# Hybrid gated linear attention and delta-rule layer with product-key expert feed-forward

A Trainium2 kernel in Tile, and a series of changes to it. Each change is traced through the code, then its result is given.

The kernel projects token tiles frame by frame in `project`, splitting fp32 operands into `F32R` high and low parts after the first frame, and parks the results in DRAM tiles such as `d_sm` and `d_cv`. A step loop over the tiles weaves generators together: `gdn_free` and `gla` for the current tile, `gdn_state` for the previous one, the next frame's `project`, and `routing` of finished tiles. `route` and `select` pick 16 experts per head; tiles in `DENSE` go through a gate matrix and dense matmuls, while the others gather rows with indirect DMAs in `u_phase`, `v_phase` and `v_slots`. Pools give each tag a fixed number of slots, and a tile waits at its first write until a slot of its tag is released. Semaphore waits between engines and DMA queues are derived from the tiles that each instruction reads and writes.

## The inputs

The reference program's inputs, by name, type and shape:

~~~text
x_prompt: float32 [1, 1024, 1024]
x_sample: float32 [1, 32, 1024]
state_gla: float32 [1, 1, 4, 64, 128]
state_gdn: float32 [1, 1, 4, 128, 128]
state_gdn_conv: float32 [1, 1, 3, 1536]
norm_mix_w: float32 [1, 1024]
w_in: float32 [1, 1024, 3608]
gla_w_gk2: float32 [1, 16, 256]
gla_b_gk: float32 [1, 256]
gla_norm_w: float32 [1, 128]
gdn_conv_w: float32 [1, 4, 1536]
gdn_a_log: float32 [1, 4]
gdn_dt_bias: float32 [1, 4]
gdn_norm_w: float32 [1, 128]
w_out: float32 [1, 1024, 1024]
norm_ffn_w: float32 [1, 1024]
peer_wq: float32 [1, 1024, 2048]
peer_k1: float32 [1, 8, 128, 128]
peer_k2: float32 [1, 8, 128, 128]
peer_u: float32 [1, 16384, 1024]
peer_v: float32 [1, 16384, 1024]
norm_final_w: float32 [1024]
~~~

## The kernel

This version passes the check below. Parts that the changes do not touch are left out, as marked.

~~~python
from contextlib import ExitStack
from itertools import chain
import numpy as np
import concourse.bass as bass
import concourse.tile as tile
from concourse import mybir
from concourse._compat import with_exitstack
from concourse.masks import make_identity
F32 = mybir.dt.float32
F32R = mybir.dt.float32r
I32 = mybir.dt.int32
U32 = mybir.dt.uint32
U8 = mybir.dt.uint8
U16 = mybir.dt.uint16
BF16 = mybir.dt.bfloat16
AF = mybir.ActivationFunctionType
ALU = mybir.AluOpType
AX = mybir.AxisListType
P = 128
D = 1024
KB = D // P
SEQ = 1024
DEC = 32
NT = SEQ // P
NTOK = SEQ + DEC
TILES = list(range(NT)) + ["S"]
EPS = 1e-6
NEG = -3.0e38
TOPK = 16
NCAND = 50
LENS = [16, 8, 5, 4, 3, 2, 2, 2]
OFFS = [0, 16, 24, 29, 33, 36, 38, 40, 42, 43, 44, 45, 46, 47, 48, 49]
PROJ = [[0], [1, 2, "S"], [3, 4, 5], [6, 7]]
GROUPS = [[0], [1, "S"], [2, 3], [4, 5], [6, 7]]
DENSE = [2, 3, 4, 5, "S"]
HALVES = [9, 8]
CB = 4
BY_SLOT = [1, 6, 7]
POOLED = [0, 1, 6, 7]
OB = 2
SB = {"s_w2k_128": 9, "s_w1k_256": 4, "s_w1k_64": 6, "s_qh": 2}
COMING = {1: [0], 2: [1, 2], 3: [3, 4]}
SCALL = 1
CP = 2
BGN = [0, 0, 14, 14, 14, 14, 14, 14, 14]
GMN = 1
GORD = [2, 3, "S", 4, 5]
GN = 3
WB = 2
WS = 0
UB = 3
VB = 5
NG = NT + 1 - len(DENSE)
WDB = 3
EARLY = [0]
SHARED = []
SH = 4
SP0 = 2
W2 = 10
TM = 4
GT = 32
def bc(ap, shape):
    return ap.to_broadcast(shape)
@with_exitstack
def layer_kernel(ctx: ExitStack, tc: tile.TileContext, A: dict):
    nc = tc.nc
    mm = nc.tensor.matmul
    const = ctx.enter_context(tc.tile_pool(name="const", bufs=1))
    dram = ctx.enter_context(tc.tile_pool(name="dram", bufs=1, space=bass.MemoryType.DRAM))
    psum = ctx.enter_context(tc.tile_pool(name="psum", bufs=1, space=bass.MemoryType.PSUM))
    gs = ctx.enter_context(tc.tile_pool(name="gs", bufs=1, side="right"))
    rctx = ExitStack()
    rt = rctx.enter_context(tc.tile_pool(name="rt", bufs=1))
    mctx = ExitStack()
    mc = mctx.enter_context(tc.tile_pool(name="mc", bufs=1))
    mx = mctx.enter_context(tc.tile_pool(name="mx", bufs=1))
    nbank = [0]
    def bank(name, stream=None):
        if stream is None:
            nbank[0] += 1
            stream = ("rt", "gla", "rt", "gla", "gdA", "gdB")[nbank[0] % 6]
        return psum.tile([P, 512], F32, name=name, tag=stream, bufs=1 if stream in ("gdA", "gdB") else 2)
    def mixer_tables():
        tc.keep_in_program_order(nc.scalar.preload_act_table_set("natural_log_exp_and_others"))
    mixer_tables()
    ident = const.tile([P, P], F32, name="ident")
    make_identity(nc, ident)
    ones = const.tile([P, P], F32, name="ones")
    nc.gpsimd.memset(ones, 1.0)
    eps = const.tile([P, 1], F32, name="eps")
    nc.vector.memset(eps, EPS)
    tri = mc.tile([P, P], F32, name="tri")
# ... lines 93 to 95 left out
    stc = mc.tile([P, P], F32, name="stc")
# ... lines 97 to 99 left out
    iota128 = const.tile([P, P], F32, name="iota128")
    nc.gpsimd.iota(iota128, pattern=[[1, P]], base=0, channel_multiplier=0,
                   allow_small_or_imprecise_dtypes=True)
    offs = const.tile([P, 15], F32, name="offs")
    for q in range(15):
        nc.gpsimd.memset(offs[:, q:q + 1], float(OFFS[q + 1]))
    noffs = const.tile([P, 15], F32, name="noffs")
    nc.vector.tensor_scalar(noffs, offs, -1.0, 1.0, op0=ALU.mult, op1=ALU.add)
    def row_bcast(name, src, n, pool):
        t = pool.tile([P, n], F32, name=name)
        nc.sync.dma_start(t, bass.AP(tensor=src.tensor, offset=src.offset, ap=[[0, P], [1, n]]))
        return t
    def ntok(t):
        return DEC if t == "S" else P
    xres, h2d, xdram = {}, {}, {}
    MD = sum(ntok(t) for t in DENSE)
    dcol = {t: i * P for i, t in enumerate(DENSE)}
    h2Td = dram.tile([P, KB, MD], F32, name="h2Td")
    where, d_sm, d_qk, d_cv, d_tm = {}, [], [], [], []
    for g, ts in enumerate(PROJ):
        for i, t in enumerate(ts):
            where[t] = g, i
        n = i * P + ntok(t)
        d_sm.append(dram.tile([64, n], F32, name=f"d_sm{g}"))
        d_qk.append(dram.tile([P, 4, n], F32, name=f"d_qk{g}"))
        d_cv.append(dram.tile([P, 12, n], F32, name=f"d_cv{g}"))
        d_tm.append(dram.tile([3, n, 512], F32, name=f"d_tm{g}"))
    gd = dram.tile([P, P // CB, MD // GT, CB * GT], F32, name="gd")
    def rms_scale(x, n, pool):
        ss = pool.tile([P, 1], F32, name="rs_ss", bufs=3)
        if pool.name == "rt":
            junk = rt.tile([P, D], BF16, name="rs_junk", tag="T")
        elif pool.name == "dv":
            junk = dn.tile([P, D], BF16, name="rs_junk", tag="w", bufs=2)
        else:
            junk = gp.tile([P, D], F32, name="rs_junk", tag="vg", bufs=VB)
        nc.scalar.activation(junk[:n], x, AF.Square, accum_out=ss[:n])
        return inverse_rms(ss, n, pool)
    def inverse_rms(ss, n, pool):
        r = pool.tile([P, 1], F32, name="rs_r", bufs=3)
        nc.scalar.activation(r[:n], ss[:n], AF.Ln, bias=eps[:n], scale=1.0 / D)
        nc.scalar.activation(r[:n], r[:n], AF.Exp, scale=-0.5)
        return r
    def transpose_rows(dst, off, src, n, halves=(0, 1), stream=None):
        for half in halves:
            p = bank("ptr", stream)
            for j in range(4):
                b = (half * 4 + j if len(halves) == 2 else j) * P
                nc.tensor.transpose(p[:, j * P:j * P + n], src[:n, b:b + P],
                                    ident[:n, :n])
            nc.scalar.copy(dst[:, half * 4:half * 4 + 4, off:off + n],
                           p.rearrange("p (j t) -> p j t", j=4)[:, :, :n])
    def col(t):
        return SEQ if t == "S" else t * P
    def split(hi, lo, x):
        nc.scalar.copy(hi, x)
        nc.vector.tensor_tensor(lo, x, hi.bitcast(F32), op=ALU.subtract)
        return hi, lo
    def mm3(out, a, b, first, last, **kw):
        mm(out, a[0], b[0], start=first, stop=False, **kw)
        mm(out, a[1], b[0], start=False, stop=False, **kw)
        mm(out, a[0], b[1], start=False, stop=last, **kw)
    aA, egA, nrA = [], [], []
    for g, ts in enumerate(PROJ):
        aA.append(mc.tile([P, len(ts), 4], F32, name=f"aA{g}"))
        egA.append(mc.tile([P, len(ts), 12], F32, name=f"egA{g}"))
        nrA.append(mc.tile([P, len(ts), 20], F32, name=f"nrA{g}"))
    def pieces(g):
        ts = PROJ[g]
        nf = sum(t != "S" for t in ts)
        return [(0, nf, P)] + [(nf, nf + 1, DEC)] * (nf < len(ts))
    def frame_gates(g, p1, smT, dtb, nexa):
        ni = len(PROJ[g])
        a, eg = aA[g], egA[g]
        sm = p1.tile([P, ni, 8], F32, name="sm")
        if len(pieces(g)) > 1:
            nc.vector.memset(sm, 0.0)
        p = bank("psm", "rt")
        for i0, i1, n in pieces(g):
            for i in range(i0, i1):
                nc.tensor.transpose(p[:n, i * 64:(i + 1) * 64], smT[:64, i * P:i * P + n], ident[:64, :64])
            nc.scalar.copy(sm[:n, i0:i1, :],
                           p[:n, 64 * i0:64 * i1].rearrange("p (i c) -> p i c", c=64)[:, :, 36:44])
        S3 = [P, ni, 4]
        x = p1.tile(S3, F32, name="gx")
        nc.vector.tensor_tensor(x, sm[:, :, 0:4], bc(dtb[:, None, :], S3), op=ALU.add)
        e = p1.tile(S3, F32, name="ge")
        nc.vector.scalar_tensor_tensor(e, x, -1.0, x, op0=ALU.mult, op1=ALU.min)
        nc.scalar.activation(e, e, AF.Exp)
        ib = p1.tile(S3, F32, name="ib")
        nc.scalar.activation(ib, sm[:, :, 4:8], AF.Exp, scale=-1.0)
        nc.scalar.activation(e, e, AF.Ln, bias=ones[:, 0:1])
        nc.vector.scalar_tensor_tensor(e, x, 0.0, e, op0=ALU.max, op1=ALU.add)
        nc.vector.tensor_tensor(a, e, bc(nexa[:, None, :], S3), op=ALU.mult)
        nc.vector.tensor_scalar(ib, ib, 1.0, None, op0=ALU.add)
        pG = bank("pdg", "rt")
        for j, m in enumerate((tri, stc, ones)):
            for i0, i1, n in pieces(g):
                o, w = (j * ni + i0) * 4, (i1 - i0) * 4
                r = P if j == 2 else n
                mm(pG[:r, o:o + w], m[:n, :r], a[:n, i0:i1, :], start=True, stop=True)
                nc.scalar.activation(eg[:r, i0:i1, 4 * j:4 * j + 4],
                                     pG[:r, o:o + w].rearrange("p (i h) -> p i h", h=4), AF.Exp)
        return ib
    def frame_norms(g, p1, ss, ib):
# ... lines 205 to 208 left out
        ln = p1.tile([P, ni, 8], F32, name="lnn")
# ... lines 210 to 218 left out
    def project(g):
        tiles = PROJ[g]
        ni = len(tiles)
        N = (ni - 1) * P + ntok(tiles[-1])
        first, last = g == 0, g == len(PROJ) - 1
        sample = tiles[-1] == "S"
        streams = ("pv", "pv", "gla", "gla", "rt", "gdA", "gdB") if first else ("pv",)
        turn = [0]
        def pbank(name):
            turn[0] += 1
            return bank(name, streams[turn[0] % len(streams)])
        xin = []
        for t in tiles:
            x = rt.tile([P, D], F32, name="x", tag="wqb", bufs=4)
            nc.sync.dma_start(x[:ntok(t)], A["xs"] if t == "S" else A["xp"][t * P:(t + 1) * P, :])
            xin.append(x)
            if t == tiles[0]:
                nmix = rt.tile([P, D], F32, name="nmix", tag="wqb", bufs=4)
                nc.sync.dma_start(nmix, bass.AP(tensor=A["nmix"].tensor, offset=A["nmix"].offset, ap=[[0, P], [1, D]]))
        if first:
            hs = [p1.tile([P, KB, P], F32, name="h", tag="hh")]
        else:
            hs = [p1.tile([P, KB, 3 * P], F32R, name=nm) for nm in ("hh", "hl")]
        def chunk(src):
            if first:
                w = p1.tile(list(src.shape), F32, name="w", tag=("wh", "wl")[turn[0] % 2], bufs=WB)
                nc.sync.dma_start(w, src)
                return w,
            w = p1.tile(list(src.shape), F32, name="w", bufs=WS) if WS else rt.tile(list(src.shape), F32, name="w", tag="wqb", bufs=4)
            nc.sync.dma_start(w, src)
            wh = p1.tile(list(src.shape), F32R, name="wh", tag="wh", bufs=WB)
            wl = p1.tile(list(src.shape), F32R, name="wl", tag="wl", bufs=WB)
            return split(wh, wl, w)
        for i, t in enumerate(tiles):
            n, x = ntok(t), xin[i]
            ss = p1.tile([P, 1], F32, name="ss", bufs=2)
            junk = rt.tile([P, D], BF16, name="rs_junk", tag="T")
            nc.scalar.activation(junk[:n], x[:n], AF.Square, accum_out=ss[:n])
            nc.scalar.activation(ss[:n], ss[:n], AF.Ln, bias=eps[:n], scale=1.0 / D)
            nc.scalar.activation(ss[:n], ss[:n], AF.Exp, scale=-0.5)
            nc.vector.scalar_tensor_tensor(x[:n], x[:n], ss[:n], nmix[:n], op0=ALU.mult, op1=ALU.mult)
            for half in range(2):
                p = pbank("ptr")
                for j in range(4):
                    b = (half * 4 + j) * P
                    nc.tensor.transpose(p[:, j * P:j * P + n], x[:n, b:b + P], ident[:n, :n])
                ks = slice(half * 4, half * 4 + 4)
                p = p.rearrange("p (j t) -> p j t", j=4)[:, :, :n]
                if first:
                    nc.scalar.copy(hs[0][:, ks], p)
                else:
                    split(*[h[:, ks, i * P:i * P + n] for h in hs], p)
            yield None
        def by_channel(src):
            p = pbank("pcm")
            for kh in range(2):
                w = chunk(src[kh])
                for a, b in [(w[0], h) for h in hs] + [(x, hs[0]) for x in w[1:]]:
                    for k in range(4):
                        mm(p[:, :N], a[:, k], b[:, kh * 4 + k, :N], start=b is hs[0] and a is w[0] and kh + k == 0,
                           stop=a is w[-1] and b is hs[0] and kh * 4 + k == KB - 1)
            return p
        def row_tile():
            return p1.tile([P, 3 * P], F32, name="row", bufs=2)
        if first:
            cw = pk["cw"] = p1.tile([P, 12, 4], F32, name="cw")
            nc.sync.dma_start(cw, A["convw"])
            pk["gw"] = p1.tile([P, 2, P], F32, name="gw")
            for i, nm in enumerate(("glanw", "gdnnw")):
                nc.sync.dma_start(pk["gw"][:, i, :],
                                    bass.AP(tensor=A[nm].tensor, offset=A[nm].offset, ap=[[0, P], [1, P]]))
            pk["hist"] = p1.tile([P, 12, 3], F32, name="hist")
            nc.vector.memset(pk["hist"], 0.0)
            pk["tails"] = p1.tile([P, 12, 3], F32, name="tails")
            nc.sync.dma_start(pk["tails"], A["sconv"])
            pk["dtb"] = row_bcast("dtb", A["dtb"], 4, p1)
            nexa = pk["nexa"] = row_bcast("nexa", A["alog"], 4, p1)
            nc.scalar.activation(nexa, nexa, AF.Exp)
            nc.vector.tensor_scalar(nexa, nexa, -1.0, None, op0=ALU.mult)
        cw, gw, hist, tails = pk["cw"], pk["gw"], pk["hist"], pk["tails"]
        p = by_channel(A["win_s"])
        row = row_tile()
        nc.scalar.copy(row[:64, :N], p[:64, :N])
        nc.sync.dma_start(d_sm[g], row[:64, :N])
        ib = frame_gates(g, p1, row, pk["dtb"], pk["nexa"])
        yield None
        ss = p1.tile([P, ni, 8], F32, name="ssn")
        if sample:
            nc.vector.memset(ss, 1.0)
        sqs = []
        def norms():
            b, sq = sqs.pop(0)
            pn = bank("pn", "rt")
            for i, t in enumerate(tiles):
                n, o = ntok(t), i * P + (3 if t == "S" else 0)
                mm(pn[:n, i:i + 1], sq[:, o:o + n], ones[:, 0:1], start=True, stop=True)
            for i0, i1, n in pieces(g):
                nc.scalar.copy(ss[:n, i0:i1, b], pn[:n, i0:i1])
            if b == 7:
                frame_norms(g, p1, ss, ib)
        for u in range(16):
# ... lines 320 to 330 left out
            L = N + 3 if sample else N
            ci = p1.tile([P, 3 * P + 3], F32, name="ci", bufs=1)
            nc.vector.tensor_copy(ci[:, 0:3], hist[:, b, :])
            nc.scalar.copy(ci[:, 3:3 + nf], p[:, :nf])
            nc.vector.tensor_copy(hist[:, b, :], ci[:, nf:nf + 3])
            if sample:
                nc.vector.tensor_copy(ci[:, nf + 3:nf + 6], tails[:, b, :])
                nc.scalar.copy(ci[:, nf + 6:L + 3], p[:, nf:N])
                nc.vector.tensor_copy(tails[:, b, :], ci[:, L:L + 3])
            nb = 3 if first else 1
            if b % nb == 0:
                rows = row_tile()[:, :nb * L].rearrange("p (b x) -> p b x", b=nb)
            row = rows[:, b % nb]
            nc.scalar.activation(row, ci[:, 0:L], AF.Copy, scale=cw[:, b, 0:1])
            for i in range(1, 4):
                nc.vector.scalar_tensor_tensor(row, ci[:, i:i + L], cw[:, b, i:i + 1], row,
                                               op0=ALU.mult, op1=ALU.add)
            if b % nb < nb - 1:
                yield None
                continue
            nc.scalar.activation(rows, rows, AF.Silu)
            mixer_tables()
            b -= nb - 1
            if b < 8:
                sq = p1.tile([P, 3 * P], F32, name="sq", bufs=1)[:, :nb * L].rearrange("p (b x) -> p b x", b=nb)
                nc.scalar.activation(sq, rows, AF.Square)
                sqs.extend((b + i, sq[:, i]) for i in range(min(nb, 8 - b)))
            nc.sync.dma_start(d_cv[g][:, b:b + nb, 0:nf], rows[:, :, 0:nf])
            if sample:
                nc.sync.dma_start(d_cv[g][:, b:b + nb, nf:], rows[:, :, nf + 3:L])
            yield None
        for u in range(6):
# ... lines 363 to 365 left out
            for kh in range(4):
                w = chunk(A["win_t"][u, kh])
                for ws, hw in [(w[0], hs)] + [(x, hs[:1]) for x in w[1:]]:
                    for i, t in enumerate(tiles):
                        n = ntok(t)
                        for k in range(2):
                            for h in hw:
                                mm(ps[i][:n], h[:, kh * 2 + k, i * P:i * P + n], ws[:, k],
                                   start=kh == 0 and k == 0 and ws is w[0] and h is hs[0] and i % 2 == 0,
                                   stop=ws is w[-1] and kh * 2 + k == KB - 1, skip_group_check=True)
                yield None
            os = []
            for i, t in enumerate(tiles):
                n = ntok(t)
                o = p1.tile([P, 256], F32, name="o", bufs=OB)
                nc.scalar.activation(o[:n], ps[i][:n], AF.Silu if c else AF.Copy)
                os.append(o)
            if c:
                mixer_tables()
# ... lines 385 to 395 left out
    def inputs(t):
        n = ntok(t)
        g, c0 = where[t][0], where[t][1] * P
        sml = mtile(t, [64, n], "sml", bufs=2)
        nc.sync.dma_start(sml, d_sm[g][:, c0:c0 + n])
        nc.vector.memset(sml[32:33], 1.0)
        qk = mtile(t, [P, 4, n], "qk", bufs=2)
        nc.sync.dma_start(qk, d_qk[g][:, :, c0:c0 + n])
        cv = mtile(t, [P, 12, n], "cv", bufs=2)
        nc.sync.dma_start(cv, d_cv[g][:, :, c0:c0 + n])
        mixT[t] = rt.tile([P, KB, n], F32, name="mixT", tag="mixS" if t == "S" else "mixT", bufs=1 if t == "S" else 3)
        return gdn_free(t, cv), gla(t, qk, sml[:33])
    def by_token(t, c):
        n = ntok(t)
        g, c0 = where[t][0], where[t][1] * P
        x = mx.tile([P, 512], F32, name=f"tm{c}", tag="tm", bufs=TM)
        nc.sync.dma_start(x[:n], d_tm[g][c, c0:c0 + n, :])
        return x
    def mtile(t, shape, name, tag=None, bufs=1):
        if t != "S":
            return mx.tile(shape, F32, name=name, tag=tag or name, bufs=bufs)
        tag = "s_" + (f"{tag}_{int(np.prod(shape[1:]))}" if tag in ("w1k", "w2k") else name)
        return sp.tile(shape, F32, name=name, tag=tag, bufs=SB.get(tag, 1))
    def out_proj(tiles):
        for t in tiles:
            xres[t] = rt.tile([P, D], F32, name="xr", bufs=2)
            nc.sync.dma_start(xres[t][:ntok(t)], A["xs"] if t == "S" else A["xp"][t * P:(t + 1) * P, :])
        for half in range(8):
            w = rt.tile([P, KB, P], F32, name="wch", tag="wqb", bufs=4)
# ... lines 425 to 433 left out
        for t in tiles:
            n = ntok(t)
            xdram[t] = dram.tile([n, D], F32, name=f"xd_{t}")
            nc.sync.dma_start(xdram[t], xres[t][:n])
    def route(tiles):
        offs = {}
        N = 0
# ... lines 441 to 443 left out
        h2T = rt.tile([P, KB, N], F32, name="h2T", bufs=1)
        nffn = rt.tile([P, D], F32, name="nffn", tag="wqb", bufs=4)
        nc.sync.dma_start(nffn, bass.AP(tensor=A["nffn"].tensor, offset=A["nffn"].offset, ap=[[0, P], [1, D]]))
        for t in tiles:
            n = ntok(t)
            r = rms_scale(xres[t][:n], n, rt)
            h2 = xres[t]
            nc.vector.scalar_tensor_tensor(h2[:n], h2[:n], r[:n], nffn[:n], op0=ALU.mult, op1=ALU.mult)
            transpose_rows(h2T, offs[t], h2, n, stream="rt")
            if t in DENSE:
                nc.sync.dma_start(h2Td[:, :, dcol[t]:dcol[t] + n], h2T[:, :, offs[t]:offs[t] + n])
            else:
                h2d[t] = dram.tile([n, D], F32, name=f"h2d_{t}")
                nc.sync.dma_start(h2d[t], h2[:n])
        vt = {t: rt.tile([P, 16, 16], F32, name="vt", bufs=2) for t in tiles}
        it = {t: rt.tile([P, 16, 16], U16, name="it", bufs=2) for t in tiles}
        for b in range(16):
            w = rt.tile([P, KB + 1, P], F32, name="wqb", tag="wqb", bufs=4)
            nc.sync.dma_start(w, A["wq"][b])
            p = bank("pq", "rt")
            for kb in range(KB):
                mm(p[:, :N], w[:, kb, :], h2T[:, kb, :], start=(kb == 0), stop=(kb == KB - 1))
            qb = rt.tile([P, N], F32, name="qb", bufs=2)
            nc.scalar.copy(qb, p[:, :N])
# ... lines 468 to 471 left out
            for i, t in enumerate(tiles):
                n = ntok(t)
                sc = rt.tile([P, P], F32, name="sc", bufs=2)
                nc.scalar.copy(sc[:n], ps[:n, i * P:(i + 1) * P])
                sc2 = rt.tile([P, P], F32, name="sc2", bufs=2)
# ... lines 477 to 487 left out
    def routing(tiles):
        yield from out_proj(tiles)
        yield from route(tiles)
    def gla(t, qk, glrT):
        n = ntok(t)
        st = "rt" if t == "S" else "gla"
        gv, g1 = by_token(t, 0), by_token(t, 1)
        if t == "S":
            S = mtile(t, [P, 2, P], "s1_S", tag="w1k", bufs=8)
            nc.sync.dma_start(S, A["sgla"].rearrange("(c two) d e -> (two d) c e", two=2))
        else:
            S = S1["P"]
        px = bank("pgx", st)
        mm(px[:n, :256], glrT, gk2, start=True, stop=True)
        xg = mtile(t, [P, 256], "xg", tag="w1k", bufs=8)
        nc.scalar.copy(xg[:n], px[:n, :256])
        la = mtile(t, [P, 256], "la", tag="w1k", bufs=8)
        nc.vector.scalar_tensor_tensor(la[:n], xg[:n], -1.0, xg[:n], op0=ALU.mult, op1=ALU.min)
# ... lines 506 to 511 left out
        G = mtile(t, [P, 2, n], "G", tag="w1k", bufs=8)
# ... lines 513 to 528 left out
        for lv in range(-1, n.bit_length() - 1):
            if lv < 0:
                qh, kh = qk[:, 0:2], qk[:, 2:4]
            else:
                s = 1 << lv
                E = mtile(t, [P, 2, n], "E", tag="w1k", bufs=8)
# ... lines 535 to 568 left out
        mix = head_norm(n, oh, None, g1, sp.tile([P, 512], F32, name="s_mix") if t == "S" else None)
# ... lines 570 to 578 left out
        if t == "S":
            nc.sync.dma_start(A["o_gla_s"].rearrange("(c two) d e -> (two d) c e", two=2), S)
        transpose_rows(mixT[t], 0, mix, n, halves=[0], stream=st)
    def head_norm(n, o, rq, gate, mix=None):
        which = "A" if rq is None else "B"
        if mix is None:
            mix = mx.tile([P, 512], F32, name="mix")
        ss = mx.tile([P, 4], F32, name="hn_ss" + which, bufs=1)
        junk = mx.tile([P, P], F32, name="hn_junk" + which)
        for h in range(4):
            nc.scalar.activation(junk[:n], o[h], AF.Square, accum_out=ss[:n, h:h + 1])
        if rq is not None:
            nc.vector.tensor_tensor(ss[:n], ss[:n], rq[:n, 4:8], op=ALU.mult)
        nc.scalar.activation(ss[:n], ss[:n], AF.Ln, bias=eps[:n], scale=1.0 / 128)
        nc.scalar.activation(ss[:n], ss[:n], AF.Exp, scale=-0.5)
        if rq is not None:
            nc.vector.tensor_tensor(ss[:n], ss[:n], rq[:n, 0:4], op=ALU.mult)
        for h in range(4):
            nc.vector.scalar_tensor_tensor(mix[:n, h * P:(h + 1) * P], o[h],
                                           ss[:n, h:h + 1], gate[:n, h * P:(h + 1) * P],
                                           op0=ALU.mult, op1=ALU.mult)
        return mix
    def gdn_free(t, cv):
# ... lines 602 to 619 left out
        LT = mtile(t, [P, 4, n], "LT", tag="w2k", bufs=W2)
# ... lines 621 to 627 left out
        QK = mtile(t, [P, 4, n], "QK", tag="w2k", bufs=W2)
        nc.vector.tensor_tensor(QK[:n], pq[:n, :4 * n].rearrange("p (h t) -> p h t", h=4), dec[:n], op=ALU.mult)
        def v3(p):
            return p[:n, :4 * n].rearrange("p (h t) -> p h t", h=4)
        X = mtile(t, [P, 4, n], "X", tag="w2k", bufs=W2)
        XT = mtile(t, [P, 4, n], "XT", tag="w2k", bufs=W2)
        idb = bc(ident[:n, None, :n], [n, 4, n])
        nlv = n.bit_length() - 1
        for lv in range(nlv):
            if lv == 0:
                ML = mtile(t, [P, 4, n], "ML", tag="w2k", bufs=W2)
# ... lines 639 to 652 left out
            def blk(x, half):
                return x.rearrange("p (b x) -> p b x", x=2 * s)[:, :, half * s:(half + 1) * s]
            def upd(x, p, half):
                xv = x[:n].rearrange("p h (b x) -> p (h b) x", x=2 * s)[:, :, half * s:(half + 1) * s]
                nc.vector.tensor_tensor(xv, xv, p[:n, :2 * n].rearrange("p (c x) -> p c x", x=s), op=ALU.subtract)
# ... lines 658 to 671 left out
    def gdn_state(t):
        n = ntok(t)
        if t == "S":
            S = mx.tile([P, 4, P], F32, name="s2_S", tag="w2k", bufs=W2)
            nc.sync.dma_start(S, A["sgdn"].rearrange("h d e -> d h e"))
        else:
            S = S2["P"]
# ... lines 679 to 681 left out
        nbr2 = nr[:, 16:20]
        pk = bank("pdk", "gdB")
        for h in range(4):
            nc.tensor.transpose(pk[:n, h * P:(h + 1) * P], cv[:, 4 + h, :], ident)
        kt = mx.tile(H4, F32, name="kt", tag="w2k", bufs=W2)
# ... lines 687 to 691 left out
        vy = mx.tile(H4, F32, name="vy", tag="w2k", bufs=W2)
# ... lines 693 to 706 left out
        z = mx.tile(H4, F32, name="z", tag="w2k", bufs=W2)
        nc.vector.tensor_tensor(z[:n], py[:n].rearrange("p (h d) -> p h d", h=4), bc(nbr2[:n, :, None], [n, 4, P]),
                                op=ALU.mult)
        zd = mx.tile(H4, F32, name="zd", tag="w2k", bufs=W2)
# ... lines 711 to 715 left out
        o = mx.tile([P, 512], F32, name="od", tag="w2k", bufs=W2)
# ... lines 717 to 732 left out
        if t == "S":
            nc.sync.dma_start(A["o_gdn_s"].rearrange("h d e -> d h e"), S)
# ... lines 735 to 737 left out
    def select(t, vt, it, h0=0, h1=8):
        n, H = ntok(t), h1 - h0
        hs = slice(h0, h1)
        v4 = vt.rearrange("p (h two) k -> p h two k", two=2)[:n, hs]
        i4 = it.rearrange("p (h two) k -> p h two k", two=2)[:n, hs]
        ca = rt.tile([P, 8, NCAND], F32, name="ca")
# ... lines 744 to 748 left out
        scv = rt.tile([P, 8, 16], F32, name="scv")
        pos = rt.tile([P, 8, 16], U16, name="pos")
        yield None
        for h in range(H):
            ca2 = rt.tile([P, NCAND], F32, name="ca2", bufs=2)
# ... lines 754 to 761 left out
        posf = rt.tile([P, 8, 16], F32, name="posf")[:n, :H]
        nc.vector.tensor_copy(posf, pos[:n, :H])
        S3 = [n, H, 16]
        M = rt.tile([P, 15, P], U8, name="M")[:n, :, :H * 16]
# ... lines 766 to 769 left out
        if h0 == 0:
            pool = rt if t in DENSE else gs
            picked[t] = [rt.tile([P, P], U16, name="i1", bufs=len(DENSE)), rt.tile([P, P], U16, name="i2", bufs=len(DENSE)),
                         pool.tile([P, P], F32, name="gate", bufs=len(DENSE) if t in DENSE else NG)]
        i1, i2, g3 = [x.rearrange("p (h k) -> p h k", h=8)[:n, hs] for x in picked[t][:3]]
        nc.scalar.copy(i1, bc(i4[:, :, 0, 0:1], S3))
        base = rt.tile([P, 8, 16], F32, name="base")[:n, :H]
# ... lines 777 to 784 left out
        q2 = rt.tile([P, 8, 16], U16, name="q2")[:n, :H]
        nc.vector.scalar_tensor_tensor(q2, posf, float(OFFS[8]), base, op0=ALU.is_lt, op1=ALU.mult)
        T = rt.tile([P, 8, 16, 8], U16, name="T")[:n, :H]
        nc.scalar.copy(T, bc(i4[:, :, 1, None, 0:8], [n, H, 16, 8]))
        for w in (8, 4, 2, 1):
            bit = rt.tile([P, 8, 16], U16, name="bit", bufs=2)[:n, :H]
# ... lines 791 to 799 left out
        gsum = rt.tile([P, 8], F32, name="gsum")[:n, :H]
# ... lines 801 to 806 left out
    def selecting(wait=False):
        while chosen or (wait and running[0]):
            if chosen:
                yield from select(*chosen.pop(0))
            else:
                yield None
    def mark_end():
        running[0] = False
        yield None
    def gate_matrix(t):
        i1, i2, gate = sel[t]
        n = ntok(t)
        ff = gx.tile([P, 2, P], F32, name="ff")
# ... lines 820 to 824 left out
        fw = gx.tile([P, 3, P], F32, name="gmf")
        nc.scalar.copy(fw[:, :, :n], p[:, :3 * n].rearrange("p (a t) -> p a t", a=3))
        f1, f2, gT = [fw[:, i, :] for i in range(3)]
        for ch in range(n // GT):
            st = gx.tile([P, P, GT], F32, name="gst", bufs=2)
            for q in range(GT // 4):
                t0 = ch * GT + q * 4
                Aq = gx.tile([P, 4, P], F32, name="gA", tag="gab", bufs=6)
                Bq = gx.tile([P, 4, P], F32, name="gB", tag="gab", bufs=6)
# ... lines 834 to 837 left out
                for j in range(4):
                    nc.scalar.activation(Aq[:, j, :], Aq[:, j, :], AF.Copy, scale=gT[:, t0 + j:t0 + j + 1])
                pm = bank("pgm", ("gla", "gdA", "gla", "gdB")[q % 4])
                for j in range(4):
                    mm(pm[:, j * P:(j + 1) * P], Aq[:, j, :], Bq[:, j, :], start=True, stop=True)
                nc.scalar.copy(st[:, :, q * 4:q * 4 + 4].rearrange("p i t -> p t i"),
                               pm.rearrange("p (t i) -> p t i", t=4))
                yield None
            nc.sync.dma_start(gd[:, :, dcol[t] // GT + ch, :], st.rearrange("p (g c) t -> p g (c t)", c=CB))
    def dense_in():
        M = MD
        hl = dn.tile([P, KB, M], F32R, name="hl")
        hh = dn.tile([P, KB, M], F32R, name="hh")
        hp = []
        for kb in range(KB):
            hx = dn.tile([P, M], F32, name="hx", tag="w", bufs=2)
            nc.sync.dma_start(hx, h2Td[:, kb, :])
            hp.append(split(hh[:, kb, :], hl[:, kb, :], hx))
        return hp
    def dense(hp):
        M = MD
        MF = M - DEC
        DQ = D // 4
        whole = DENSE[:-1]
        acc = [dv.tile([P, D], F32, name=f"acc{t}") for t in whole]
        accS = dv.tile([P, DQ], F32, name="accS")
        pS = bank("pS", "gdB")
        vrows = A["v"].rearrange("(a b) d -> b a d", b=P)
        for j in range(P // CB):
            G = dv.tile([P, M // GT, CB, GT], F32, name="G", bufs=2)
# ... lines 868 to 870 left out
            for b in range(CB):
                blk = j * CB + b
                ux = dv.tile([P, KB, P], F32, name="ux", tag="vx", bufs=4)
                nc.sync.dma_start(ux, A["ut"][blk])
                uh = dv.tile([P, KB, P], F32R, name="uh", bufs=2)
                ul = dv.tile([P, KB, P], F32R, name="ul", bufs=2)
                u = split(uh, ul, ux)
                w = dn.tile([P, M], F32, name="w", bufs=2)
# ... lines 879 to 893 left out
                wh = dv.tile([P, MF], F32R, name="wh", bufs=CB)
                wl = dv.tile([P, MF], F32R, name="wl", bufs=CB)
                ws.append(split(wh, wl, w[:, :MF]))
                vx = dv.tile([P, D], F32, name="vx", tag="vx", bufs=4)
                nc.sync.dma_start(vx, vrows[blk])
                vh = dv.tile([P, D], F32R, name="vh", bufs=CB)
                vl = dv.tile([P, D], F32R, name="vl", bufs=CB)
# ... lines 901 to 917 left out
        nf = dv.tile([P, D], F32, name="nfD", tag="vx", bufs=4)
        load_nfin(nf)
        def whole_norm(ti):
            final_norm(acc[ti], dv, nf)
            nc.sync.dma_start(A["yp"][whole[ti] * P:(whole[ti] + 1) * P, :], acc[ti])
        def short_norm():
            sq = dn.tile([P, 2, P], F32, name="sq", tag="w", bufs=2)
            nc.vector.tensor_tensor(accS, accS, pS[:, :DQ], op=ALU.add)
            ss = dv.tile([P, 1], F32, name="rs_ss", bufs=3)
            nc.scalar.activation(sq.rearrange("p a b -> p (a b)"), accS, AF.Square, accum_out=ss)
            part = sq[:, 0, :DEC]
            nc.vector.tensor_reduce(out=part, in_=ident.rearrange("p (c t) -> p t c", c=4), axis=AX.X, op=ALU.add)
            fold = sq[:, 1, :]
            nc.vector.tensor_copy(fold.rearrange("p (c t) -> p c t", c=4), bc(part[:, None, :], [P, 4, DEC]))
            pn = bank("pn", "gdA")
            mm(pn[:, 0:1], fold, ss, start=True, stop=True)
            r = inverse_rms(pn[:, 0:1], P, dv)
            nfS = dn.tile([P, DQ], F32, name="nfS", tag="w", bufs=2)
            for c in range(4):
                nc.sync.dma_start(nfS[c * DEC:(c + 1) * DEC], bass.AP(
                    tensor=A["nfin"].tensor, offset=A["nfin"].offset + c * DQ, ap=[[0, DEC], [1, DQ]]))
            nc.vector.scalar_tensor_tensor(accS, accS, r, nfS, op0=ALU.mult, op1=ALU.mult)
            for c in range(4):
                nc.sync.dma_start(A["ys"][:, c * DQ:(c + 1) * DQ], accS[c * DEC:(c + 1) * DEC, :])
# ... lines 942 to 945 left out
    def load_nfin(dst):
        nc.sync.dma_start(dst, bass.AP(tensor=A["nfin"].tensor, offset=A["nfin"].offset, ap=[[0, P], [1, D]]))
    def final_norm(x, pool, nf):
        r = rms_scale(x, P, pool)
        nc.vector.scalar_tensor_tensor(x, x, r, nf, op0=ALU.mult, op1=ALU.mult)
    def idx_of(ap):
        return bass.IndirectOffsetOnAxis(ap=ap, axis=0)
    def row_numbers(t, hs):
        if hs.start == 0:
            picked[t] += [rt.tile([P, P], F32, name="ef"), gs.tile([P, P], I32, name="ei", bufs=NG)]
        i1, i2, _, ef, ei = [x[:, hs.start * 16:hs.stop * 16] for x in picked[t]]
        nc.vector.scalar_tensor_tensor(ef, i1, 128.0, i2, op0=ALU.mult, op1=ALU.add)
        nc.vector.tensor_copy(ei, ef)
    def prepare_rows(t):
        _, _, gate, ef, ei = picked[t]
        if t in BY_SLOT:
            return ei, None, gate
        eiT = gs.tile([P, P], I32, name="eiT", bufs=NG - len(BY_SLOT))
        pe = bank("pe", "rt")
        nc.tensor.transpose(pe[:, :P], ef, ident)
        nc.vector.tensor_copy(eiT, pe[:, :P])
        return ei, eiT, gate
    def u_phase(t, ei, eiT, gate):
        act = gs.tile([P, P], F32, name="act", bufs=2)
        h2 = ge.tile([P, D], F32, name="h2", bufs=1)
        nc.sync.dma_start(h2, h2d[t])
        yield None
        for k in range(P):
            e = t == 0 or k % 4 < 3
            g = (ge if e else gp).tile([P, D], F32, name="ug", bufs=UB if e else 1)
# ... lines 976 to 983 left out
        with tc.high_priority():
# ... lines 985 to 989 left out
            if t not in BY_SLOT:
                wT = gs.tile([P, P], F32, name="wT", bufs=2)
# ... lines 992 to 995 left out
    def v_phase(t):
# ... lines 997 to 999 left out
        for r in range(32):
            wd = gp.tile([P, 4, 32], F32, name="wd", bufs=WDB)
# ... lines 1002 to 1004 left out
            for c in range(4):
                tok = c * 32 + r
                g = gp.tile([P, D], F32, name="vg", bufs=VB)
# ... lines 1008 to 1016 left out
        x = gp.tile([P, D], F32, name="xf", tag="vg", bufs=VB)
# ... lines 1018 to 1021 left out
        nf = gp.tile([P, D], F32, name="nf", tag="vg", bufs=VB)
        load_nfin(nf)
        final_norm(x, gp, nf)
        nc.sync.dma_start(A["yp"][t * P:(t + 1) * P, :], x)
    def v_slots(t, more):
        _, _, ei, act = ready[t]
        x = gp.tile([P, D], F32, name="xf", tag="vg", bufs=VB)
        nc.sync.dma_start(x, xdram[t])
        for k in range(P):
            if more and k % 8 >= 4:
                g = ge.tile([P, D], F32, name="ug", bufs=UB) if k % 8 < 7 else gp.tile([P, D], F32, name="ug", bufs=1)
            else:
                g = gp.tile([P, D], F32, name="vg", bufs=VB)
            nc.gpsimd.indirect_dma_start(out=g, out_offset=None, in_=A["v"], in_offset=idx_of(ei[:, k:k + 1]))
            if t in SHARED and k % SH == SH - 1:
                nc.scalar.activation(g, g, AF.Copy, scale=act[:, k:k + 1])
                if k == SH - 1:
                    y = g
                else:
                    nc.gpsimd.tensor_tensor(y, y, g, op=ALU.add)
            else:
                nc.vector.scalar_tensor_tensor(x, g, act[:, k:k + 1], x, op0=ALU.mult, op1=ALU.add)
            yield None
        if t in SHARED:
            nc.vector.tensor_tensor(x, x, y, op=ALU.add)
        nf = gp.tile([P, D], F32, name="nf", tag="vg", bufs=VB)
        load_nfin(nf)
        final_norm(x, gp, nf)
        nc.sync.dma_start(A["yp"][t * P:(t + 1) * P, :], x)
    def urgent(gen):
        while True:
            with tc.high_priority():
                if next(gen, 0) == 0:
                    return
            yield None
    def some(gen, n, pace=1):
        while n is None or n > 0:
            for _ in range(pace):
                if next(gen, 0) == 0:
                    return
            n = n and n - 1
            yield None
    def values(t, more):
        return v_slots(t, more) if t in BY_SLOT else urgent(v_phase(t))
    def weave(*gens):
        gens = [g for g in gens if g is not None]
        while gens:
            for g in list(gens):
                if next(g, 0) == 0:
                    gens.remove(g)
    ready = {}
    p1ctx = ExitStack()
    p1 = p1ctx.enter_context(tc.tile_pool(name="p1", bufs=1))
    spctx = ExitStack()
    sp = spctx.enter_context(tc.tile_pool(name="sp", bufs=1, side="right"))
    weave(project(0))
    lmt = mc.tile([P, 7, P], BF16, name="lmt")
    lm0 = mc.tile([P, P], F32, name="lm0")
    lmw = mc.tile([P, P], F32, name="lmw", tag="eps2")
    lmu = mc.tile([P, 8, P], U8, name="lmu")
# ... lines 1082 to 1099 left out
    gk2 = mc.tile([33, 256], F32, name="gk2")
    nc.vector.memset(gk2, 0.0)
    nc.sync.dma_start(gk2[:16], A["gk2"])
    nc.sync.dma_start(gk2[32:33], A["bgk"])
    S1, S2 = {}, {}
    S1["P"] = mc.tile([P, 2, P], F32, name="s1_P")
    S2["P"] = mc.tile([P, 4, P], F32, name="s2_P")
    nc.gpsimd.memset(S1["P"], 0.0)
    nc.gpsimd.memset(S2["P"], 0.0)
    sel, picked, mixT = {}, {}, {}
    gdn_pending = {}
    behind, chosen = iter(()), []
    coming = {k: project(g) for g, ks in COMING.items() for k in ks[:1]}
    for g, ks in COMING.items():
        for k in ks[1:]:
            coming[k] = coming[ks[0]]
    for k in range(NT + 1):
        parts = [selecting(), some(behind, BGN[k])]
        if k in coming:
            last = coming[k] is not coming.get(k + 1)
            parts.append(some(coming[k], None if last else 13, 1 if not last else CP))
        if k:
            parts.append(gdn_state(k - 1) if k != SCALL + 1 else chain(gdn_state(k - 1), gdn_state("S")))
        if k < NT:
            parts += inputs(k)
        if k == SCALL:
            parts += inputs("S")
        weave(*parts)
        if k == SCALL + 1:
            spctx.close()
            ge = ctx.enter_context(tc.tile_pool(name="ge", bufs=1, side="right", reuse_waits="tile"))
        if k in coming and last and k + 1 not in coming:
            p1ctx.close()
            gp = ctx.enter_context(tc.tile_pool(name="gp", bufs=1, side="right", reuse_waits="tile"))
        for g in GROUPS:
            if k and max(t for t in g if t != "S") == k - 1:
                if g is GROUPS[0]:
                    with tc.high_priority():
                        weave(routing(g))
                        weave(selecting())
                else:
                    behind = chain(behind, routing(g))
    nc.sync.dma_start(A["o_gla_p"].rearrange("(c two) d e -> (two d) c e", two=2), S1["P"])
    nc.sync.dma_start(A["o_gdn_p"].rearrange("h d e -> d h e"), S2["P"])
    mctx.close()
    gx = rctx.enter_context(tc.tile_pool(name="gx", bufs=1, reuse_waits="tile"))
    dn = ctx.enter_context(tc.tile_pool(name="dn", bufs=1, side="right", reuse_waits="tile"))
    running = [True]
    gms = chain(*(gate_matrix(t) for t in GORD[:GN]))
    weave(selecting(True), chain(behind, mark_end()), some(gms, None, GMN))
    weave(selecting(), chain(gms, *(gate_matrix(t) for t in GORD[GN:])))
    hp = dense_in()
    rctx.close()
    dv = ctx.enter_context(tc.tile_pool(name="dv", bufs=1, reuse_waits="tile"))
# ... lines 1154 to 1159 left out
OUTS = dict(yp=(SEQ, D), ys=(DEC, D), o_gla_p=(4, 64, 128), o_gdn_p=(4, 128, 128), o_conv_p=(128, 12, 3),
            o_gla_s=(4, 64, 128), o_gdn_s=(4, 128, 128), o_conv_s=(128, 12, 3))
def prepare(x_prompt, x_sample, state_gla, state_gdn, state_gdn_conv, norm_mix_w, w_in, gla_w_gk2, gla_b_gk,
# ... lines 1163 to 1166 left out
    gq, gk, gv, glr, gg, dqkv, da, db, dz = [w[:, a:b] for a, b in zip(edges[:-1], edges[1:])]
    def rows(m):
        return m.reshape(KB, P, m.shape[1]).transpose(1, 0, 2)
    wc = np.concatenate([gq, gk, dqkv, gv, gg, dz], 1)
    wsm = np.zeros((D, P), w.dtype)
    wsm[:, 0:16], wsm[:, 36:40], wsm[:, 40:44] = glr, da, db
    def parts(m, k):
        return rows(m).reshape(P, KB // k, k, m.shape[1]).transpose(1, 0, 2, 3)
    win_c = np.stack([parts(wc[:, i:i + P], 4) for i in range(0, 2048, P)])
# ... lines 1176 to 1193 left out
def kernel(**inputs):
# ... lines 1195 to 1198 left out
    for name, a in prepare(**inputs).items():
        a = np.ascontiguousarray(a)
        arrays[name] = a
        A[name] = nc.dram_tensor(name, a.shape, mybir.dt.from_np(a.dtype), kind="ExternalInput").ap()
    for name, shape in OUTS.items():
        A[name] = nc.dram_tensor(name, shape, F32, kind="ExternalOutput").ap()
# ... lines 1205 to 1207 left out
    def conv(a):
        return np.ascontiguousarray(a.transpose(2, 1, 0)).reshape(1, 1, 3, 1536)
# ... lines 1210 to 1212 left out
~~~

## The check

Each version is built for the chip and then run in the instruction-level simulator with its race detector on. The run must end, and the outputs must be finite and agree with the reference within bounds. A version can fail by a data race (a PSUM bank conflict among them), a semaphore race, a deadlock, NaN or inf, wrong values, a read of memory that it has not written, or a refusal by the build. The simulator fills memory that was never written with NaN and refuses most reads of bytes that still belong to an earlier tile. Tile gives a tile its slot at its first write; tiles of one tag take their slots in the order in which the code first writes them, while other ready work may be reordered; a deadlock over slots is found when the kernel is built.

## Change 1, to the kernel above

~~~diff
--- before.py
+++ after.py
@@ -229,7 +229,7 @@
             return bank(name, streams[turn[0] % len(streams)])
         xin = []
         for t in tiles:
-            x = rt.tile([P, D], F32, name="x", tag="wqb", bufs=4)
+            x = rt.tile([P, D], F32, name="x", tag="xr", bufs=2)
             nc.sync.dma_start(x[:ntok(t)], A["xs"] if t == "S" else A["xp"][t * P:(t + 1) * P, :])
             xin.append(x)
             if t == tiles[0]:
~~~

The change moves the `x` input tiles of `project` from the four-slot `wqb` tag of `rt` to the two-slot `xr` tag that `out_proj` uses for `xres`. Two things are to be checked: whether the third `x` of a frame can get its slot from the first, and whether no `x` waits for an `xres` whose `route` needs `wqb` slots queued behind `chunk` tiles of that `project`.

In `project`, the loop that fills `xin` writes every `x` of a frame before any is used. Frame 1 has three, for 1, 2 and "S". The third needs the first one's slot, whose last readers are its transposes; those need `nmix`, `ident` and a bank, never the third `x`. That place holds.

`GROUPS` entry `[1, "S"]` joins `behind` after step 2, and `project(3)` starts in step 3. There `some(behind, BGN[k])` stands earlier in `parts`, so `xres[1]` and `xres["S"]` take both `xr` slots and tile 6's `x` waits for one. `route` releases them only after eight `wch` tiles and `nffn`, all on `wqb`.

`weave` mixes `project(3)`'s `wqb` tiles among those. `nmix` keeps a slot until it has multiplied the `x` of tiles 6 and 7. The two `win_s` chunks fill both `wh` slots (`WB = 2`), and their matmuls need `hs`, made from that `x`. Later `w` chunks cannot be split and keep their slots too, so `wqb` is full before the `wch` tiles and `nffn` have all passed. The next `wch` waits for `wqb`, `route` for it, and `x` for `route`.

Verdict: it deadlocks.

Result: the version deadlocked.

~~~text
DeadlockException: Deadlock detected!
Tile x_6438 (needed by I-6439, InstDMACopy from kernel.py::233) is waiting for a slot of tag 'xr' of pool 'rt' (bufs=2); all of that tag's slots are held by xr_6412, xr_6414.
Tile base_10513 (needed by I-10514, InstMemset from kernel.py::777) is waiting for a slot of tag 'base' (without tag= or offset=, a tile's tag is its name) of pool 'rt' (bufs=1); all of that tag's slots are held by base_9885.
Tile ci_7343 (needed by I-7344, InstTensorCopy from kernel.py::333) is waiting for a slot of tag 'ci' (without tag= or offset=, a tile's tag is its name) of pool 'p1' (bufs=1); all of that tag's slots are held by ci_7160.
[cut]
~~~

## Change 2, to the kernel above

~~~diff
--- before.py
+++ after.py
@@ -337,27 +337,20 @@
                 nc.vector.tensor_copy(ci[:, nf + 3:nf + 6], tails[:, b, :])
                 nc.scalar.copy(ci[:, nf + 6:L + 3], p[:, nf:N])
                 nc.vector.tensor_copy(tails[:, b, :], ci[:, L:L + 3])
-            nb = 3 if first else 1
-            if b % nb == 0:
-                rows = row_tile()[:, :nb * L].rearrange("p (b x) -> p b x", b=nb)
-            row = rows[:, b % nb]
-            nc.scalar.activation(row, ci[:, 0:L], AF.Copy, scale=cw[:, b, 0:1])
+            row = row_tile()
+            nc.scalar.activation(row[:, :L], ci[:, 0:L], AF.Copy, scale=cw[:, b, 0:1])
             for i in range(1, 4):
-                nc.vector.scalar_tensor_tensor(row, ci[:, i:i + L], cw[:, b, i:i + 1], row,
+                nc.vector.scalar_tensor_tensor(row[:, :L], ci[:, i:i + L], cw[:, b, i:i + 1], row[:, :L],
                                                op0=ALU.mult, op1=ALU.add)
-            if b % nb < nb - 1:
-                yield None
-                continue
-            nc.scalar.activation(rows, rows, AF.Silu)
+            nc.scalar.activation(row[:, :L], row[:, :L], AF.Silu)
             mixer_tables()
-            b -= nb - 1
             if b < 8:
-                sq = p1.tile([P, 3 * P], F32, name="sq", bufs=1)[:, :nb * L].rearrange("p (b x) -> p b x", b=nb)
-                nc.scalar.activation(sq, rows, AF.Square)
-                sqs.extend((b + i, sq[:, i]) for i in range(min(nb, 8 - b)))
-            nc.sync.dma_start(d_cv[g][:, b:b + nb, 0:nf], rows[:, :, 0:nf])
+                sq = p1.tile([P, 3 * P], F32, name="sq", bufs=1)
+                nc.scalar.activation(sq[:, :L], row[:, :L], AF.Square)
+                sqs.append((b, sq))
+            nc.sync.dma_start(d_cv[g][:, b, 0:nf], row[:, 0:nf])
             if sample:
-                nc.sync.dma_start(d_cv[g][:, b:b + nb, nf:], rows[:, :, nf + 3:L])
+                nc.sync.dma_start(d_cv[g][:, b, nf:], row[:, nf + 3:L])
             yield None
         for u in range(6):
             c, hf = divmod(u, 2)
~~~

The change drops the grouping of three convolution blocks per `row` tile in the first projection, so every block has its own `row`, `Silu` and `d_cv` store, and every block below 8 its own `sq`. Two things are to be checked: whether `norms` consumes each `sq` before the single `sq` slot is needed again, and whether the slices of `row` written up to `L` cover all that `norms` and the `d_cv` stores read.

In the lines removed, `nb = 3 if first else 1` is 1 for frames 1 to 3. There `rows` was one `row` tile cut to `L`, `sq` held one block, and `sqs` received one entry per block below 8. The new lines make the same tiles and accesses for those frames. Frame 0 now runs the same body: one `sq`, one entry, and still one `yield None` per block. The lines that call `norms` are outside the diff, and each call pops one entry and reads it with its matmuls, so the single slot turns over in frame 0 as the code already makes it do in the others. The two `row` slots are released by the `Square` read and the `d_cv` stores, coded in the same pass.

Frame 0 has `N = L = 128`; `norms` reads columns 0 to 127. In frame 1, `nf = 256`, `N = 288` and `L = 291`. The sample's offset is 2·128 + 3 = 259, and 32 columns end at 291. The stores read `0:256` and `259:291`, which fill 288 columns of `d_cv`. All lie below `L`, which the convolution writes.

Verdict: it passes the check.

Result: the version passed the check.

## Change 3, on top of change 2

~~~diff
--- before.py
+++ after.py
@@ -30,7 +30,7 @@
 NCAND = 50
 LENS = [16, 8, 5, 4, 3, 2, 2, 2]
 OFFS = [0, 16, 24, 29, 33, 36, 38, 40, 42, 43, 44, 45, 46, 47, 48, 49]
-PROJ = [[0], [1, 2, "S"], [3, 4, 5], [6, 7]]
+PROJ = [[0, 1, "S"], [2, 3, 4], [5, 6, 7]]
 GROUPS = [[0], [1, "S"], [2, 3], [4, 5], [6, 7]]
 DENSE = [2, 3, 4, 5, "S"]
 HALVES = [9, 8]
@@ -39,8 +39,7 @@
 POOLED = [0, 1, 6, 7]
 OB = 2
 SB = {"s_w2k_128": 9, "s_w1k_256": 4, "s_w1k_64": 6, "s_qh": 2}
-COMING = {1: [0], 2: [1, 2], 3: [3, 4]}
-SCALL = 1
+COMING = {1: [0, 1], 2: [2, 3]}
 CP = 2
 BGN = [0, 0, 14, 14, 14, 14, 14, 14, 14]
 GMN = 1
@@ -229,21 +228,15 @@
             return bank(name, streams[turn[0] % len(streams)])
         xin = []
         for t in tiles:
-            x = rt.tile([P, D], F32, name="x", tag="wqb", bufs=4)
+            x = rt.tile([P, D], F32, name="x", tag="xr", bufs=2)
             nc.sync.dma_start(x[:ntok(t)], A["xs"] if t == "S" else A["xp"][t * P:(t + 1) * P, :])
             xin.append(x)
             if t == tiles[0]:
                 nmix = rt.tile([P, D], F32, name="nmix", tag="wqb", bufs=4)
                 nc.sync.dma_start(nmix, bass.AP(tensor=A["nmix"].tensor, offset=A["nmix"].offset, ap=[[0, P], [1, D]]))
-        if first:
-            hs = [p1.tile([P, KB, P], F32, name="h", tag="hh")]
-        else:
-            hs = [p1.tile([P, KB, 3 * P], F32R, name=nm) for nm in ("hh", "hl")]
+        hh = p1.tile([P, KB, 3 * P], F32R, name="hh")
+        hl = p1.tile([P, KB, 3 * P], F32R, name="hl")
         def chunk(src):
-            if first:
-                w = p1.tile(list(src.shape), F32, name="w", tag=("wh", "wl")[turn[0] % 2], bufs=WB)
-                nc.sync.dma_start(w, src)
-                return w,
             w = p1.tile(list(src.shape), F32, name="w", bufs=WS) if WS else rt.tile(list(src.shape), F32, name="w", tag="wqb", bufs=4)
             nc.sync.dma_start(w, src)
             wh = p1.tile(list(src.shape), F32R, name="wh", tag="wh", bufs=WB)
@@ -263,20 +256,17 @@
                     b = (half * 4 + j) * P
                     nc.tensor.transpose(p[:, j * P:j * P + n], x[:n, b:b + P], ident[:n, :n])
                 ks = slice(half * 4, half * 4 + 4)
-                p = p.rearrange("p (j t) -> p j t", j=4)[:, :, :n]
-                if first:
-                    nc.scalar.copy(hs[0][:, ks], p)
-                else:
-                    split(*[h[:, ks, i * P:i * P + n] for h in hs], p)
+                split(hh[:, ks, i * P:i * P + n], hl[:, ks, i * P:i * P + n],
+                      p.rearrange("p (j t) -> p j t", j=4)[:, :, :n])
             yield None
         def by_channel(src):
             p = pbank("pcm")
             for kh in range(2):
                 w = chunk(src[kh])
-                for a, b in [(w[0], h) for h in hs] + [(x, hs[0]) for x in w[1:]]:
+                for a, b in ((w[0], hh), (w[0], hl), (w[1], hh)):
                     for k in range(4):
-                        mm(p[:, :N], a[:, k], b[:, kh * 4 + k, :N], start=b is hs[0] and a is w[0] and kh + k == 0,
-                           stop=a is w[-1] and b is hs[0] and kh * 4 + k == KB - 1)
+                        mm(p[:, :N], a[:, k], b[:, kh * 4 + k, :N], start=b is hh and a is w[0] and kh + k == 0,
+                           stop=a is w[1] and kh * 4 + k == KB - 1)
             return p
         def row_tile():
             return p1.tile([P, 3 * P], F32, name="row", bufs=2)
@@ -358,14 +348,14 @@
             ps = [acc[i // 2][:, (i % 2) * 256:(i % 2) * 256 + 256] for i in range(ni)]
             for kh in range(4):
                 w = chunk(A["win_t"][u, kh])
-                for ws, hw in [(w[0], hs)] + [(x, hs[:1]) for x in w[1:]]:
+                for ws, hs in ((w[0], (hh, hl)), (w[1], (hh,))):
                     for i, t in enumerate(tiles):
                         n = ntok(t)
                         for k in range(2):
-                            for h in hw:
+                            for h in hs:
                                 mm(ps[i][:n], h[:, kh * 2 + k, i * P:i * P + n], ws[:, k],
-                                   start=kh == 0 and k == 0 and ws is w[0] and h is hs[0] and i % 2 == 0,
-                                   stop=ws is w[-1] and kh * 2 + k == KB - 1, skip_group_check=True)
+                                   start=kh == 0 and k == 0 and ws is w[0] and h is hh and i % 2 == 0,
+                                   stop=ws is w[1] and kh * 2 + k == KB - 1, skip_group_check=True)
                 yield None
             os = []
             for i, t in enumerate(tiles):
@@ -1112,13 +1102,15 @@
             last = coming[k] is not coming.get(k + 1)
             parts.append(some(coming[k], None if last else 13, 1 if not last else CP))
         if k:
-            parts.append(gdn_state(k - 1) if k != SCALL + 1 else chain(gdn_state(k - 1), gdn_state("S")))
+            parts.append(gdn_state(k - 1) if k != 2 else chain(gdn_state(1), gdn_state("S")))
+        if k == 0:
+            free_s, gla_s = inputs("S")
         if k < NT:
             parts += inputs(k)
-        if k == SCALL:
-            parts += inputs("S")
+        if k < 2:
+            parts.append((free_s, gla_s)[k])
         weave(*parts)
-        if k == SCALL + 1:
+        if k == 2:
             spctx.close()
             ge = ctx.enter_context(tc.tile_pool(name="ge", bufs=1, side="right", reuse_waits="tile"))
         if k in coming and last and k + 1 not in coming:
~~~

The change regroups `PROJ` into three frames, makes the first use the `hh`/`hl` split, moves `x` to tag `xr`, and spreads the sample's generators over steps 0 to 2. Two things are to be checked: whether three `x` tiles per frame and `xres` can share two `xr` slots without a cyclic wait, and whether the sample's `sp` tiles have slots from `inputs("S")` until their last readers.

The `xr` tag is first written in this order: 0, 1, "S" by `project(0)`; 2, 3, 4 in step 0; `xres[0]` after step 1; 5, 6, 7 in step 2; then `xres[1]` and `xres["S"]` in step 3. Within a frame the third `x` waits for the first one's transposes, which need no later `x`. `COMING` drains `project(1)` in step 1, and `weave(routing(g))` issues all of group `[0]` before step 2. So `xres[0]` needs no `wqb` tile behind a chunk of `project(2)`, and no project starts after step 2. No `x` waits for an `xres` that waits for it.

`inputs("S")` runs at `k == 0`, after `weave(project(0))` stored frame 0, which holds "S". Its `sml`, `qk` and `cv` have their own `sp` tags, used by the sample alone. `free_s` runs in step 0 and its printed tiles use `s_w2k_128`; `gla_s` runs in step 1 and uses the `s_w1k` tags. `gdn_state("S")` runs in step 2, so the printed tiles on each `sp` tag keep the order they had before, and no other tile takes those tags. Each `weave` exhausts its generators, so every `sp` reader is issued before `spctx.close()` at `k == 2`.

Verdict: it passes the check.

Result: the version passed the check.

## Change 4, on top of change 3

~~~diff
--- before.py
+++ after.py
@@ -921,13 +921,13 @@
                     tensor=A["nfin"].tensor, offset=A["nfin"].offset + c * DQ, ap=[[0, DEC], [1, DQ]]))
             nc.vector.scalar_tensor_tensor(accS, accS, r, nfS, op0=ALU.mult, op1=ALU.mult)
             for c in range(4):
-                nc.sync.dma_start(A["ys"][:, c * DQ:(c + 1) * DQ], accS[c * DEC:(c + 1) * DEC, :])
+                nc.scalar.dma_start(A["ys"][:, c * DQ:(c + 1) * DQ], accS[c * DEC:(c + 1) * DEC, :])
         whole_norm(0)
         short_norm()
         for ti in range(1, len(whole)):
             whole_norm(ti)
     def load_nfin(dst):
-        nc.sync.dma_start(dst, bass.AP(tensor=A["nfin"].tensor, offset=A["nfin"].offset, ap=[[0, P], [1, D]]))
+        nc.scalar.dma_start(dst, bass.AP(tensor=A["nfin"].tensor, offset=A["nfin"].offset, ap=[[0, P], [1, D]]))
     def final_norm(x, pool, nf):
         r = rms_scale(x, P, pool)
         nc.vector.scalar_tensor_tensor(x, x, r, nf, op0=ALU.mult, op1=ALU.mult)
@@ -1005,7 +1005,7 @@
         nf = gp.tile([P, D], F32, name="nf", tag="vg", bufs=VB)
         load_nfin(nf)
         final_norm(x, gp, nf)
-        nc.sync.dma_start(A["yp"][t * P:(t + 1) * P, :], x)
+        nc.scalar.dma_start(A["yp"][t * P:(t + 1) * P, :], x)
     def v_slots(t, more):
         _, _, ei, act = ready[t]
         x = gp.tile([P, D], F32, name="xf", tag="vg", bufs=VB)
~~~

The change issues the `ys` stores, the `load_nfin` loads and the `yp` store of `v_phase` from the scalar queue instead of sync. Two things are to be checked: whether the `load_nfin` DMA can get its `vg` or `vx` slot without depending on scalar work queued behind it, and whether the stores of `accS` and `x` wait for the vector writes that finish them.

In `v_slots` the `vg` tag has `VB = 5` slots. `x` holds one, 128 gathers `g` follow, and `nf` is written after the loop. Each `g` is read by the vector `scalar_tensor_tensor` into `x`; `SHARED` is empty, so no scalar instruction touches one. In `v_phase`, `nf` again follows the gather loop. The `junk` of `rms_scale`, a scalar write on `vg`, is coded after `load_nfin(nf)`. In `dense`, `nf` follows all 128 blocks of `ux` and `vx` tiles on its four `vx` slots, so the scalar copies of `split` stand ahead of it. No slot that these loads need depends on scalar work behind them.

`accS` is finished by the vector product with `r` and `nfS`, and `x` by the vector product in `final_norm`. The stores name those same tiles, so each is held behind the vector write by a wait on the vector engine. The Trainium skill, page "DMA: Bandwidth & Descriptors", puts such a wait on the issuing sequencer before dispatch, so the scalar queue holds the store until the data is final. The four `ys` stores write disjoint columns.

Verdict: it passes the check.

Result: the version passed the check.
